# A change to a kernel

A Trainium2 kernel in raw Bass. Each change is traced through the code before it is run; then its result is given, and at the end why.

## The inputs

From the reference program:

~~~python
D_MODEL = 1024
BATCH = 1
SEQ = 256
DEPTH = 1
D_MIX = 2 * D_MODEL
EPS = 1e-6
NEG_INF = -1e30
ATT_WIDTH = D_MIX // 4
ATT_HEAD_DIM = 64
ATT_HEADS = ATT_WIDTH // ATT_HEAD_DIM
MOBA_BLOCK = 256
MOBA_TOPK = 3
MOBA_Q_CHUNK = 32
SSM_WIDTH = D_MIX // 2
SSM_HEAD_DIM = 64
SSM_HEADS = SSM_WIDTH // SSM_HEAD_DIM
SSM_GROUPS = 2
SSM_STATE = 128
SSM_CONV = 4
SSM_CHUNK = 128
SSM_CONV_DIM = SSM_WIDTH + 2 * SSM_GROUPS * SSM_STATE
MLSTM_WIDTH = D_MIX // 4
MLSTM_HEAD_DIM = 128
MLSTM_HEADS = MLSTM_WIDTH // MLSTM_HEAD_DIM
MLSTM_CONV = 4
MLSTM_CHUNK = 128
FFN_HIDDEN = 11 * D_MODEL // 4
FFN_CONV = 3
PROJ_SIZES = (ATT_WIDTH, ATT_WIDTH, ATT_WIDTH,
              SSM_WIDTH, SSM_CONV_DIM, SSM_HEADS,
              2 * MLSTM_WIDTH, MLSTM_WIDTH, MLSTM_WIDTH,
              MLSTM_HEADS, MLSTM_HEADS)
P_IN = sum(PROJ_SIZES)
kernel_name = "hybrid_moba_ssd_mlstm_convglu"
~~~

The reference program's inputs, by name, type and shape:

~~~text
x: float32 [1, 256, 1024]
norm1_w: float32 [1, 1024]
w_in: float32 [1, 1024, 6168]
q_norm_w: float32 [1, 64]
k_norm_w: float32 [1, 64]
ssm_conv_w: float32 [1, 4, 1536]
ssm_conv_b: float32 [1, 1536]
ssm_dt_bias: float32 [1, 16]
ssm_a_log: float32 [1, 16]
ssm_d: float32 [1, 16]
ssm_norm_w: float32 [1, 1024]
mlstm_conv_w: float32 [1, 4, 1024]
mlstm_conv_b: float32 [1, 1024]
mlstm_i_bias: float32 [1, 4]
mlstm_f_bias: float32 [1, 4]
mlstm_norm_w: float32 [1, 512]
w_out: float32 [1, 2048, 1024]
norm2_w: float32 [1, 1024]
ffn_w_up: float32 [1, 1024, 5632]
ffn_conv_w: float32 [1, 3, 2816]
ffn_conv_b: float32 [1, 2816]
ffn_w_down: float32 [1, 2816, 1024]
~~~

## The kernel

This version passes the check below. Parts that the changes do not touch are left out, as marked.

~~~python
from contextlib import ExitStack
import concourse.bass as bass
from concourse import mybir
F32 = mybir.dt.float32
F32R = mybir.dt.float32r
ACT = mybir.ActivationFunctionType
ALU = mybir.AluOpType
AX = mybir.AxisListType
P = 128
EPS = 1e-6
NEG = -1e30
def columns(D, SH):
    AW, SW = D // 2, D
    MW = D // 2
# ... lines 15 to 17 left out
    o_mqk = o_dt + SH
    o_mv = o_mqk + 2 * MW
    o_mo = o_mv + MW
    o_if = o_mo + MW
    GC = 512
    groups = [o_xbc, o_xbc + GC, o_xbc + 2 * GC, o_mqk, o_mqk + GC, o_mv, 0, AW, o_mo, 2 * AW, o_z, o_z + GC]
# ... lines 24 to 31 stand in the diff
    SW = D
    SH, NG = SW // 64, 2
    MW = D // 2
    MH = MW // P
    FH = A["w_down"].shape[0] * 2
    FC = FH // P
    FJ = FC // 2
    GC = 512
# ... lines 40 to 42 left out
    assert (T, D, SH, AH, MH) == (256, 1024, 16, 8, 4) and FC % 2 == 0 and FJ % 2 == 1
    GROUPS, _, _ = columns(D, SH)
# ... lines 45 to 47 left out
    U_FFN = U_OUT + len(OUT_PAIRS)
    POOL_UNITS = (4, 6, 8, 10, 12)
    NR = 3
    with ExitStack() as ctx:
        def sb(name, shape, dt=F32):
            return ctx.enter_context(nc.sbuf_tensor(name, shape, dt))
# ... lines 54 to 60 stand in the diff
        hT_hi, hT_lo = hT[:, :, 0, :], hT[:, :, 1, :]
        mixT_hi = sb("mixT_hi", [P, 8, T], F32R)
        mixT_lo = sb("mixT_lo", [P, 8, T], F32R)
        xn = sb("xn", [P, NT, D])
        stat = sb("stat", [P, 40])
        par = sb("par", [P, P + 4 * FC + 2 + 4 + SH])
        ident = sb("ident", [P, P])
        cmask = sb("cmask", [P, 384])
        ones = sb("ones", [P, P])
        gr = sb("gr", [P, 2, T])
        rbc = sb("rbc", [P, T])
        rdiag = sb("rdiag", [P, NT, P])
        epsc = sb("epsc", [P, 1])
        expa = sb("expa", [16, 1])
        ld = sb("ld", [16, T])
        mrow = sb("mrow", [4, T])
        mstart = sb("mstart", [4, 1])
        cols = sb("cols", [P, 6 * 16 + 5 * 4])
        sums = sb("sums", [P, AH, 8])
        sums2 = sb("sums2", [P, 2, NT * AH])
        vaug = sb("vaug", [P, NT, MH, VA])
        mqkT = sb("mqkT", [P, 8, T])
        acc = sb("acc", [P, 2, 2, T])
        junk = acc[:, :, :, :].rearrange("p a b t -> p (a b t)")
        xbcT = sb("xbcT", [P, 12, T])
        qkT = xbcT
        v_att = xbcT[:, 8:12, :].rearrange("p c t -> p (c t)").rearrange("p (c n) -> p c n", c=NT)
        so_b = sb("so_b", [P, 1024])
        so = so_b[:, :].rearrange("p (c n) -> p c n", c=NT)
        seg_b = sb("seg_b", [P, 2048])
        seg = seg_b[:, :].rearrange("p (a h c l) -> p a c h l", a=2, c=NT, h=4)
        w24 = seg_b[:, 2 * P:2 * P + KD * 68].rearrange("p (k n) -> p k n", k=KD)
        pr = seg_b[:, 0:5 * 384].rearrange("p (a n) -> p a n", a=5)
        xdt_b = sb("xdt_b", [P, 2048])
# ... lines 95 to 97 left out
        sz_b = sb("sz_b", [P, 2048])
# ... lines 99 to 103 left out
        xw_b = sb("xw_b", [P, 1056])
        ktok = xw_b[:, 0:512].rearrange("p (h e) -> p h e", h=MH)
        Cst = xw_b[:, 512:512 + MH * VA].rearrange("p (h e) -> p h e", h=MH)
        Wm_b = sb("Wm_b", [P, NT * MH * VA])
        Wm = Wm_b[:, 0:1024].rearrange("p (h c t) -> p h c t", h=MH, c=NT)
        w24hi, w24lo = (m[:, :, :].rearrange("p c t -> p (c t)")[:, 0:KD * 68].rearrange("p (k n) -> p k n", k=KD)
                        for m in (mixT_hi, mixT_lo))
        nu = Wm_b[:, :].rearrange("p (c h e) -> p c h e", c=NT, h=MH)
        st_b = sb("st_b", [P, 1024])
# ... lines 113 to 116 left out
        cb_b = sb("cb_b", [P, 512])
        cbT = cb_b[:, :].rearrange("p (g c l) -> p g c l", g=NG, c=NT)
        glu = cb_b[:, :].rearrange("p (i t) -> p i t", i=2)
        btok = sb("btok", [P, NG, P])
        gT_hi = mixT_hi[:, 0:4, :].rearrange("p (a i) t -> p a i t", a=2)
        gT_lo = mixT_lo[:, 0:4, :].rearrange("p (a i) t -> p a i t", a=2)
        pj = [ctx.enter_context(nc.psum_tensor(f"pj{i}", [P, 1024], F32)) for i in range(2)]
        mx = [ctx.enter_context(nc.psum_tensor(f"mx{i}", [P, 1024], F32)) for i in range(2)]
        bank = [mx[0][:, 0:512], mx[0][:, 512:1024], mx[1][:, 0:512], mx[1][:, 512:1024]]
        four = mx[1][:, :].rearrange("p (b x) -> p b x", b=2)[:, :, 0:2 * VA] \
            .rearrange("p b (h e) -> p b h e", e=VA)[:, :, :, 0:P + 1]
        def four_of(ap):
# ... lines 129 to 141 stand in the diff
            seg_exp seg_masked mt_ready y_ps y_added
            kt_ps ktok_ready sc_ps sw_ready cst_ps cst_copied num0_ps nu_part int1_ps int1_done num1_ps
            h_ready mnorm_sq mnorm_ssq mnorm_rt ml_rows mlT_ps mlT_hi mlT_lo
            qk_sq qk_ms qk_rt qk_rows qkT_ps qk_normed s_ps p_masked p_exp p_scaled pT_ps pT_copied o_ps att_hi att_lo
            yg_ready yg_ssq yg_ms yg_rt ssm_rows ssmT_ps ssmT_hi ssmT_lo
            x2_ps x2_ready ssq2 ms2 rt2 r2_ready rdiag_ready rbc_ps rbc_ready h2_ps h2_hi h2_lo gscaled
# ... lines 148 to 159 stand in the diff
            return A["w_up"][bass.ds(j * (2 * P) + half * P, P), :]
        def down_unit(j):
            return A["w_down"][bass.ds(j * P, P), :]
        def step_unit(i, c):
            return i * 3 + (U_FFN + 2 + c)
        def step_slot(c):
            return (U_FFN + 2 + c) % NR
        def landed(u):
            return 16 * (u // NR + (1 if u % NR else 0))
# ... lines 169 to 172 left out
        def high(h, part):
            return pj[h][:, :].rearrange("p (j x) -> p j x", j=2)[:, :, part * T:(part + 1) * T]
        def ffn_steps(eng, step):
            step(0, 0, first=True)
            with eng.Fori(0, (FJ - 3) // 2) as m:
                step(m * 2 + 1, 1)
                step(m * 2 + 2, 0)
# ... lines 180 to 187 stand in the diff
                eng.wait_ge(s.lo_pool, POOL_UNITS.index(u) + 1)
            elif isinstance(u, int):
                eng.wait_ge(s.lo_done, u - 1 - sum(v < u for v in POOL_UNITS))
            else:
                eng.wait_ge(s.lo_done, u + (-1 - len(POOL_UNITS)))
# ... lines 193 to 195 left out
        def _(sp):
            def slot_free(u):
                if not isinstance(u, int) or u >= NR:
                    lo_ready(sp, u - NR)
            def keep_rows():
                sp.wait_ge(s.rows_mx, 1)
                sp.dma_start(ld_rows.ap().rearrange("o (r t) -> (o r) t", t=T), ld[:, :]).then_inc(s.rows_kept, 16)
                sp.dma_start(m_rows_d.ap().rearrange("o (r t) -> (o r) t", t=T), mrow[:, :]).then_inc(s.rows_kept, 16)
            def spread_m():
                sp.wait_ge(s.rows_kept, 32)
                sp.dma_start(Wm_b[:, 0:1024], m_rows_d.ap().to_broadcast([P, MH * T])).then_inc(s.mb_spread, 16)
            def spread_ld(j):
                if j >= 2:
                    sp.wait_ge(s.y_ps, j - 1)
                sp.dma_start(seg_b[:, (j % 2) * 1024:(j % 2 + 1) * 1024],
# ... lines 211 to 226 stand in the diff
                slot_free(U_OUT + i)
                sp.dma_start(wraw[:, (U_OUT + i) % NR, :], out_unit(i)).then_inc(wdma[(U_OUT + i) % NR], 16)
            def load_up(u, slot, j, half):
                slot_free(u)
                sp.dma_start(wraw[:, slot, :], up_unit(j, half)).then_inc(wdma[slot], 16)
            def load_down(u, slot, j):
                slot_free(u)
                sp.dma_start(wraw[:, slot, :], down_unit(j)).then_inc(wdma[slot], 16)
            for half in range(2):
                load_up(U_FFN + half, (U_FFN + half) % NR, 0, half)
            with sp.Fori(0, FJ - 1) as i:
# ... lines 238 to 241 left out
            sp.wait_ge(s.res_ready, 2)
            sp.dma_start(out[0, 0:P, :], x_sb[:, 0, :]).then_inc(s.out_done, 16)
            for half in range(2):
                cs = slice(half * 512, (half + 1) * 512)
                sp.wait_ge(s.res_ready, 3 + half)
                sp.dma_start(out[0, P:T, cs], x_sb[:, 1, cs]).then_inc(s.out_done, 16)
            sp.wait_ge(s.out_done, 16 * 3)
        NCONST = 9
        @block.gpsimd
        def _(pool):
            n = [0]
            def const(ins):
# ... lines 254 to 264 stand in the diff
                                     pattern=[[-1, P]], channel_multiplier=1))
            const(pool.affine_select(out=cmask[:, P:384], in_=cmask[:, P:384], compare_op=ALU.is_ge, fill=NEG, base=P,
# ... lines 267 to 277 stand in the diff
            nc.gpsimd.tensor_tensor(w24lo, w24, w24hi.bitcast(F32), ALU.subtract).then_inc(s.w24_lo, 1)
            def split(u):
                pool.wait_ge(s.hi_done, hi_count(u))
                nc.gpsimd.tensor_tensor(wlo[:, u % NR, :], wraw[:, u % NR, :], whi[:, u % NR, :].bitcast(F32),
                                        ALU.subtract).then_inc(s.lo_pool, 1)
# ... lines 283 to 301 left out
        def _(act):
            def split(u, slot=None, count=None):
                if slot is None:
                    slot, count = u % NR, landed(u)
                act.wait_ge(wdma[slot], count)
                if not isinstance(u, int) or u >= NR:
                    act.wait_ge(s.unit_done, u - NR + 1)
                nc.scalar.copy(whi[:, slot, :], wraw[:, slot, :]).then_inc(s.hi_done, 1)
            def row_norm(ready, ssq, ms, rt, col, between=None):
                for t in range(NT):
# ... lines 312 to 314 left out
                    nc.scalar.activation(junk, x_sb[:, t, :], ACT.Square,
# ... lines 316 to 319 left out
            def transposed_hi(ps_sem, hi_sem, dst, pcol, banks, only=None):
                for b in range(banks) if only is None else [only]:
                    act.wait_ge(ps_sem, b + 1)
                    for i in range(2):
                        c = 2 * b + i
                        nc.scalar.activation(dst[:, c, :], bank[b][:, i * T:(i + 1) * T], ACT.Copy,
                                             scale=par[:, pcol + c:pcol + c + 1]).then_inc(hi_sem, 1)
            def group_computed(g):
                act.wait_ge(s.unit_done, 2 * g + 2)
            def conv_params(g, b, i, tap):
                c = (g - 3 if g >= 3 else g) * 4 + 2 * b + i
                return (p_mcw + 8 * tap + c, p_mcb + c) if g >= 3 else (p_scw + 12 * tap + c, p_scb + c)
            def conv_base(g, b):
# ... lines 333 to 335 left out
                for i in range(2):
                    w, bias = conv_params(g, b, i, 3)
                    k = 2 * b + i
                    nc.scalar.activation(acc[:, b, i, :], pj[g % 2][:, k * T:(k + 1) * T], ACT.Identity,
                                         bias=par[:, bias:bias + 1], scale=par[:, w:w + 1]).then_inc(s.conv_base, 1)
            def conv_act(g, b):
                act.wait_ge(s.conv_done, 2 * g + b + 1)
                c = (g - 3 if g >= 3 else g) * 4 + 2 * b
# ... lines 344 to 349 stand in the diff
                act.wait_ge(s.rows_v, 1)
                nc.scalar.activation(r_l, r_v, ACT.Ln).then_inc(s.rows_l, 1)
            def rows_exps():
                act.wait_ge(s.rows_mx, 1)
                nc.scalar.activation(r_dec[:, 0:P], ld[:, 0:P], ACT.Exp, bias=ld[:, P - 1:P], scale=-1.0).then_inc(s.rows_ex, 1)
                nc.scalar.activation(r_dec[:, P:T], ld[:, P:T], ACT.Exp).then_inc(s.rows_ex, 1)
                nc.scalar.activation(r_enm, r_enm, ACT.Exp, scale=-1.0).then_inc(s.rows_ex, 1)
                nc.scalar.activation(r_wi[:, P:T], mrow[:, P:T], ACT.Exp, bias=mstart[:, 0:1], scale=-1.0).then_inc(s.rows_ex, 1)
            def w_exp():
                act.wait_ge(s.mb_spread, 16)
                act.wait_ge(s.cols_ready, 3)
                for h in range(MH):
                    for c in range(NT):
                        nc.scalar.activation(Wm[:, h, c, :], Wm[:, h, c, :], ACT.Exp, scale=-1.0,
# ... lines 364 to 377 left out
            def mv_copy():
                group_computed(G_MV)
                nc.scalar.copy(vaug[:, :, :, 0:P],
                               pj[G_MV % 2][:, :].rearrange("p (c h d) -> p c h d", c=NT, h=MH)).then_inc(s.mv_ready, 1)
# ... lines 382 to 387 left out
            def qk_square(g):
                group_computed(g)
                nc.scalar.activation(qk_rows[:, g - G_AQ, :], pj[g % 2][:, :], ACT.Square).then_inc(s.qk_sq, 1)
# ... lines 391 to 394 left out
            def qk_evac(i):
                act.wait_ge(s.qkT_ps, i + 1)
                nc.scalar.activation(qkT[:, 4 * i:4 * i + 4, :], mx[0][:, :].rearrange("p (c t) -> p c t", c=4), ACT.Copy,
                                     scale=par[:, p_qn + i:p_qn + i + 1]).then_inc(s.qk_normed, 1)
            def av_copy():
                group_computed(G_AV)
                nc.scalar.copy(v_att, pj[G_AV % 2][:, :].rearrange("p (c n) -> p c n", c=NT)).then_inc(s.av_ready, 1)
            def mo_evac():
                group_computed(G_MO)
                nc.scalar.activation(so, pj[G_MO % 2][:, :].rearrange("p (c n) -> p c n", c=NT), ACT.Sigmoid).then_inc(s.mo_ready, 1)
# ... lines 405 to 491 left out
            at(23, transposed_hi, s.mlT_ps, s.mlT_hi, mixT_hi[:, 4:8, :], p_mn, 2)
            at(23, p_exp, 6)
            at(23, p_exp, 7)
            first_at(25, att_hi, 2)
            first_at(26, att_hi, 3)
            at(24, pT_copy, 6)
            at(24, pT_copy, 7)
            at(25, y_norm)
# ... lines 500 to 527 stand in the diff
                for job, args in first_jobs.get(u, []):
                    job(*args)
                split(u + 2)
                for job, args in jobs.get(u, []):
                    job(*args)
            def x2_square(half, t):
                act.wait_ge(s.x2_ready, 2 * half + t + 1)
                cs = slice(half * 512, (half + 1) * 512)
                nc.scalar.activation(xn[:, t, cs], x_sb[:, t, cs], ACT.Square,
                                     accum_out=stat[:, 32 + 2 * half + t:33 + 2 * half + t]).then_inc(s.ssq2, 1)
            def x2_hi(half):
                for b in (2 * half, 2 * half + 1):
                    act.wait_ge(s.h2_ps, b + 1)
                    for i in range(2):
                        c = 2 * b + i
                        nc.scalar.activation(hT_hi[:, c, :], bank[b][:, i * T:(i + 1) * T], ACT.Copy,
                                             scale=par[:, p_n2 + c:p_n2 + c + 1]).then_inc(s.h2_hi, 1)
# ... lines 545 to 553 left out
            def low_copy(i, h):
                act.wait_ge(s.unit_done, up_count(i, h))
                nc.scalar.copy(low[:, h, :, :], high(h, 1)).then_inc(s.low_copied, 1)
            def gate_base(i, b):
                act.wait_ge(s.gscaled, i + 1)
                for k in range(2):
                    nc.scalar.activation(acc[:, 0, k, :], gr[:, k, :], ACT.Identity,
                                         bias=par[:, bass.ds(i * 2 + (p_fcb + k), 1)],
                                         scale=par[:, bass.ds(i * 2 + (p_fcw + 2 * FC + k), 1)]).then_inc(s.gbase, 1)
            def last_gate(i, b):
                for k in range(2):
# ... lines 565 to 567 left out
                    nc.scalar.activation(acc[:, 0, k, :], gr[:, k, :], ACT.Identity,
                                         bias=par[:, p_fcb + 2 * i + k:p_fcb + 2 * i + k + 1],
                                         scale=par[:, p_fcw + 2 * FC + 2 * i + k:p_fcw + 2 * FC + 2 * i + k + 1]).then_inc(s.gbase, 1)
# ... lines 571 to 603 left out
        def _(dve):
# ... lines 605 to 615 left out
            def split(u, slot=None):
# ... lines 617 to 620 left out
                dve.wait_ge(s.hi_done, hi_count(u))
                nc.vector.tensor_tensor(wlo[:, slot, :], wraw[:, slot, :], whi[:, slot, :].bitcast(F32),
                                        ALU.subtract).then_inc(s.lo_done, 1)
            def row_norm(ssq, ms, rt, rows, col, before=None):
                for t in range(NT):
# ... lines 626 to 629 left out
                    nc.vector.tensor_scalar(r, stat[:, col + t:col + t + 1], 1.0 / D, EPS, ALU.mult, ALU.add).then_inc(ms, 1)
                    dve.wait_ge(rt, t + 1)
                    link(nc.vector.reciprocal(r, r))
                    nc.vector.tensor_scalar(xn[:, t, :], x_sb[:, t, :], r, None, ALU.mult).then_inc(rows, 1)
            def transposed_lo(hi_sem, lo_sem, dst_hi, dst_lo, pcol, banks, only=None):
                for b in range(banks) if only is None else [only]:
                    dve.wait_ge(hi_sem, 2 * b + 2)
                    for i in range(2):
                        c = 2 * b + i
                        nc.vector.scalar_tensor_tensor(out=dst_lo[:, c, :], in0=bank[b][:, i * T:(i + 1) * T],
                                                       scalar=par[:, pcol + c:pcol + c + 1], in1=dst_hi[:, c, :].bitcast(F32),
                                                       op0=ALU.mult, op1=ALU.subtract).then_inc(lo_sem, 1)
            def rows_softplus():
                dve.wait_ge(s.small_ps, 1)
# ... lines 644 to 692 left out
            def xs_evac(c, half):
                dve.wait_ge(s.xs_ps, 2 * c + half + 1)
                ps = bank[2 * c + half].rearrange("p (h d) -> p h d", h=8)
                cs = slice(half * GC, (half + 1) * GC)
# ... lines 697 to 702 left out
                nc.vector.tensor_tensor(of(xdt[:, c, cs]), ps, heads(cols[:, d:d + 8], 64), ALU.mult).then_inc(s.xs_done, 1)
            def inter_evac():
                dve.wait_ge(s.inter_ps, 1)
                for g in range(NG):
                    cs = slice(g * GC, (g + 1) * GC)
# ... lines 708 to 711 left out
                nc.vector.tensor_tensor(xn[:, 1, :], xn[:, 1, :], xw_b[:, 0:1024], ALU.add).then_inc(s.inter_done, 1)
# ... lines 713 to 795 left out
            def att_lo(r):
                dve.wait_ge(s.att_hi, r + 1)
                nc.vector.tensor_tensor(mixT_lo[:, r, :], bank[3][:, 0:T], mixT_hi[:, r, :].bitcast(F32),
                                        ALU.subtract).then_inc(s.att_lo, 1)
            def y_gate():
                dve.wait_ge(s.y_added, 4)
                dve.wait_ge(s.z_ready, 2 * NT)
                for c in range(NT):
                    nc.vector.tensor_tensor(xn[:, c, :], xn[:, c, :], sz[:, c, :], ALU.mult).then_inc(s.yg_ready, 1)
# ... lines 805 to 858 left out
            for r in (2, 3):
                first_at(23 + r, att_lo, r)
            at(23, transposed_lo, s.mlT_hi, s.mlT_lo, mixT_hi[:, 4:8, :], mixT_lo[:, 4:8, :], p_mn, 2)
            at(23, p_scale, 6)
            at(23, p_scale, 7)
# ... lines 864 to 895 stand in the diff
                split(u + 2)
                for job, args in jobs.get(u, []):
                    job(*args)
            def add_mix(half, t):
                if half and t:
                    dve.wait_ge(s.unit_done, U_FFN)
                else:
                    dve.wait_ge(s.x2_ps, 2 * half + t + 1)
                cs = slice(half * 512, (half + 1) * 512)
                nc.vector.tensor_tensor(x_sb[:, t, cs], x_sb[:, t, cs], pj[t][:, cs], ALU.add).then_inc(s.x2_ready, 1)
            def x2_lo(half):
                for b in (2 * half, 2 * half + 1):
                    dve.wait_ge(s.h2_hi, 2 * b + 2)
                    for i in range(2):
                        c = 2 * b + i
                        nc.vector.scalar_tensor_tensor(out=hT_lo[:, c, :], in0=bank[b][:, i * T:(i + 1) * T],
                                                       scalar=par[:, p_n2 + c:p_n2 + c + 1], in1=hT_hi[:, c, :].bitcast(F32),
                                                       op0=ALU.mult, op1=ALU.subtract).then_inc(s.h2_lo, 1)
            def x2_ms():
                dve.wait_ge(s.ssq2, 4)
                link(nc.vector.tensor_tensor(stat[:, 36:38], stat[:, 32:34], stat[:, 34:36], ALU.add))
                nc.vector.tensor_scalar(stat[:, 36:38], stat[:, 36:38], 1.0 / D, EPS, ALU.mult, ALU.add).then_inc(s.ms2, 1)
            def x2_root():
# ... lines 919 to 921 left out
                for t in range(NT):
                    nc.vector.tensor_scalar(rdiag[:, t, :], ident[:, :], stat[:, 38 + t:39 + t], None, ALU.mult).then_inc(s.rdiag_ready, 1)
# ... lines 924 to 959 left out
            def gate_lo(i, b):
                dve.wait_ge(s.ghi, i + 1)
                nc.vector.tensor_tensor(gT_lo[:, b, :, :], glu, gT_hi[:, b, :, :].bitcast(F32), ALU.subtract).then_inc(s.glo, 1)
# ... lines 963 to 984 left out
            for k in range(2):
# ... lines 986 to 991 left out
                for back in (1, 2):
# ... lines 993 to 995 left out
                    ins = nc.vector.scalar_tensor_tensor(out=acc[:, 0, k, back:T], in0=gr[:, k, 0:T - back], scalar=par[:, w:w + 1],
# ... lines 997 to 1001 left out
                nc.vector.tensor_tensor(gT_lo[:, b, k, :], glu[:, k, :], gT_hi[:, b, k, :].bitcast(F32), ALU.subtract).then_inc(s.glo, 1)
            for k in range(2 * NT):
                dve.wait_ge(s.last_ps, k + 1)
                t, cs = k // 2, slice(k % 2 * 512, (k % 2 + 1) * 512)
                nc.vector.scalar_tensor_tensor(out=x_sb[:, t, cs], in0=mx[t][:, cs], scalar=stat[:, 38 + t:39 + t], in1=x_sb[:, t, cs],
                                               op0=ALU.mult, op1=ALU.add).then_inc(s.res_ready, 1)
        @block.tensor
        def _(pe):
            def products(ps, a_hi, a_lo, b_hi, b_lo, start, stop, shared=False):
                pe_mm = nc.tensor.matmul
                pe_mm(ps, a_hi, b_hi, start=start, stop=False, skip_group_check=shared)
                pe_mm(ps, a_hi, b_lo, start=False, stop=False, skip_group_check=shared)
                return pe_mm(ps, a_lo, b_hi, start=False, stop=stop, skip_group_check=shared)
            def channels_first(ps, slot, half, turned=None, pieces=None, between=None):
                for k in range(4):
                    kk = half * 4 + k
                    if k == 2 and between:
# ... lines 1019 to 1029 stand in the diff
                        ins = products(ps[:, c * T:(c + 1) * T], whi[:, slot, w], wlo[:, slot, w], hT_hi[:, kk, :], hT_lo[:, kk, :],
                                       kk == 0 and c % 2 == 0, kk == KD - 1, shared=True)
                return ins
            def tokens_first(ps, slot, half):
                for k in range(4):
                    kk = half * 4 + k
                    w = slice(k * 512, (k + 1) * 512)
                    for t in range(NT):
                        q = slice(t * P, (t + 1) * P)
                        ins = products(ps[:, t * 512:(t + 1) * 512], hT_hi[:, kk, q], hT_lo[:, kk, q],
                                       whi[:, slot, w], wlo[:, slot, w], kk == 0, kk == KD - 1)
                return ins
            def rows_times_pair(dst, a_hi, a_lo, slot, first, last, ready=None, z_read=False):
                for k in range(2):
                    if ready:
                        ready(k)
                    for t in range(NT):
                        if z_read and k == 0:
                            pe.wait_ge(s.z_ready, NT * (t + 1))
                        q = slice(t * P, (t + 1) * P)
                        for half in range(2):
                            w = slice(k * 1024 + half * 512, k * 1024 + (half + 1) * 512)
                            ins = products(dst[t][:, half * 512:(half + 1) * 512], a_hi[k][:, q], a_lo[k][:, q],
                                           whi[:, slot, w], wlo[:, slot, w], first and k == 0, last and k == 1)
                return ins
            def transpose(dst, src, k=P):
# ... lines 1056 to 1070 stand in the diff
                    pe.wait_ge(s.lo_T, k + 1)
                    ins = products(bank[0][0:68, 0:T], w24hi[:, k, :], w24lo[:, k, :],
                                   hT_hi[:, k, :], hT_lo[:, k, :], k == 0, k == KD - 1)
                ins.then_inc(s.small_ps, 1)
            def cols_turn():
                pe.wait_ge(s.rows_sc, 1)
                pe.wait_ge(s.rows_ex, 4)
                lo, hi = slice(0, P), slice(P, T)
# ... lines 1079 to 1093 left out
            def bc():
                pe.wait_ge(s.conv_act, 6)
                pe.wait_ge(s.xs_done, 2)
                for g in range(NG):
                    for c in range(NT):
                        q = slice(c * P, (c + 1) * P)
                        k = 2 * g + c
                        ins = mm(bank[0][:, k * P:(k + 1) * P], xbcT[:, 8 + g, q], xbcT[:, 10 + g, q])
# ... lines 1102 to 1105 left out
            def state():
                pe.wait_ge(s.bc_copied, 2)
                pe.wait_ge(s.xs_done, 4)
                for g in range(NG):
                    ins = mm(bank[2 + g], btok[:, g, :], xw_b[:, g * GC:(g + 1) * GC])
                ins.then_inc(s.st_ps, 1)
            def inter():
                pe.wait_ge(s.st_copied, 1)
                for g in range(NG):
                    ins = mm(bank[2 + g], xbcT[:, 10 + g, P:T], Sst[:, g, :])
# ... lines 1116 to 1173 left out
            def s_out(h):
# ... lines 1175 to 1180 left out
                mm(bank[h % 2][:, P:384], q[:, P:T], k).then_inc(s.s_ps, 1)
# ... lines 1182 to 1190 left out
            def o_out(h):
# ... lines 1192 to 1197 left out
                mm(o[:, P:T], v_att[:, 1, 64 * h:64 * h + 64], pT[:, h % 4, T:384], False, True).then_inc(s.o_ps, 1)
# ... lines 1199 to 1206 left out
            def ssm_turn():
# ... lines 1208 to 1210 left out
                turn_rows(s.ssm_rows, s.ssmT_ps)
# ... lines 1212 to 1234 left out
            for r in range(5):
# ... lines 1236 to 1242 left out
                    at(21 + r, o_out, 2 * r - 1)
                if r < 4:
                    at(21 + r, pT_out, 2 * r + 1)
                if r == 1:
                    at(22, s_out, 6)
# ... lines 1248 to 1255 stand in the diff
                g, half = divmod(u, 2)
                if half == 0 and g >= 2:
                    pe.wait_ge(*read_by[g - 2])
# ... lines 1259 to 1266 stand in the diff
                    job(*args)
            def mix(kc):
                if 4 <= kc < 12:
                    return hT_hi[:, kc - 4, :], hT_lo[:, kc - 4, :]
                c = kc if kc < 4 else kc - 8
                return mixT_hi[:, c, :], mixT_lo[:, c, :]
            def mix_ready(kc):
                if kc < 4:
                    pe.wait_ge(s.att_lo, kc + 1)
                elif kc < 12:
# ... lines 1277 to 1279 left out
            for i, kc in enumerate(OUT_PAIRS[:-1]):
# ... lines 1281 to 1283 left out
                rows_times_pair(pj, [a for a, _ in parts], [b for _, b in parts], u % NR, i == 0, False,
                                lambda k: mix_ready(kc + k), i == 0).then_inc(s.unit_done, 1)
                for job, args in jobs.get(u, []):
                    job(*args)
            def last_pair(half, t):
                kc, u = OUT_PAIRS[-1], U_FFN - 1
                for k in range(2):
                    a_hi, a_lo = mix(kc + k)
                    w = slice(k * 1024 + half * 512, k * 1024 + (half + 1) * 512)
                    ins = products(pj[t][:, half * 512:(half + 1) * 512], a_hi[:, t * P:(t + 1) * P], a_lo[:, t * P:(t + 1) * P],
                                   whi[:, u % NR, w], wlo[:, u % NR, w], False, k == 1)
                return ins
            def x2_turn(half):
                for t in range(NT):
                    pe.wait_ge(s.x2_ready, 2 * half + t + 1)
                    for c in range(4 * half, 4 * half + 4):
                        ins = transpose(bank[c // 2][:, (c % 2) * T + t * P:(c % 2) * T + (t + 1) * P], x_sb[:, t, c * P:(c + 1) * P])
                        if t == NT - 1 and c % 2:
                            ins.then_inc(s.h2_ps, 1)
            def spread_r():
                pe.wait_ge(s.rdiag_ready, NT)
                for t in range(NT):
                    ins = mm(bank[0][:, t * P:(t + 1) * P], ones[:, :], rdiag[:, t, :])
# ... lines 1307 to 1313 left out
            last_pair(1, 1).then_inc(s.unit_done, 1)
            def down(i, b, slot, unit, first=False, last=False):
# ... lines 1316 to 1319 left out
                rows_times_pair(mx, [gT_hi[:, b, k, :] for k in range(2)], [gT_lo[:, b, k, :] for k in range(2)],
                                slot, first, last).then_inc(s.unit_done, 1)
            def up(h, slot, ks, turned=None):
                for k in ks:
                    if turned:
                        pe.wait_ge(turned, k + 1)
                    for j in range(2):
                        w = slice(k * 256 + j * P, k * 256 + (j + 1) * P)
                        ps = pj[h][:, j * 512:(j + 1) * 512]
# ... lines 1329 to 1341 left out
            up(0, U_FFN % NR, rest, s.h2_lo).then_inc(s.unit_done, 1)
            spread_r()
            up(1, (U_FFN + 1) % NR, rest).then_inc(s.unit_done, 1)
            def step(i, b, first=False, last=False):
                for h in range(2):
                    pe.wait_ge(s.summed, i * 2 + (h + 1))
                    lo_ready(pe, step_unit(i, h))
                    up(h, step_slot(h), range(KD)).then_inc(s.unit_done, 1)
# ... lines 1350 to 1353 left out
            for k in range(2):
                pe.wait_ge(s.glo, FJ + k)
                for t in range(NT):
                    q = slice(t * P, (t + 1) * P)
                    for half in range(2):
                        w = slice(k * 1024 + half * 512, k * 1024 + (half + 1) * 512)
                        ins = products(mx[t][:, half * 512:(half + 1) * 512], gT_hi[:, b, k, q], gT_lo[:, b, k, q],
                                       whi[:, slot, w], wlo[:, slot, w], False, k == 1)
                        if k:
                            ins.then_inc(s.last_ps, 1)
def laid_out(inputs):
    import numpy as np
    x = np.ascontiguousarray(inputs["x"])
    D = x.shape[2]
    KD = D // P
    SH = inputs["ssm_d"].shape[1]
    groups, o_dt, o_if = columns(D, SH)
    w_in, w_out = np.asarray(inputs["w_in"])[0], np.asarray(inputs["w_out"])[0]
    w_up, w_down = np.asarray(inputs["ffn_w_up"])[0], np.asarray(inputs["ffn_w_down"])[0]
    FH = w_down.shape[0]
    FC = FH // P
    def rows_to_lines(w, k):
        n = w.shape[0] // (k * P)
        return w.reshape(n, k, P, w.shape[1]).transpose(0, 2, 1, 3).reshape(n * P, k * w.shape[1])
    up = [np.concatenate([w_up[:, j * P:(j + 1) * P], w_up[:, FH + j * P:FH + (j + 1) * P]], axis=1) for j in range(FC)]
    w24 = np.zeros((P, KD, 68), np.float32)
    for c, n, o in ((0, SH, o_dt), (32, 4, o_if + 4), (64, 4, o_if)):
        w24[:, :, c:c + n] = w_in[:, o:o + n].reshape(KD, P, n).transpose(1, 0, 2)
    par = np.zeros((P, P + 4 * FC + 2 + 4 + SH), np.float32)
    col = 0
    for name in ("norm1_w", "norm2_w", "ssm_conv_w", "ssm_conv_b", "mlstm_conv_w", "mlstm_conv_b", "mlstm_norm_w", "ssm_norm_w",
                 "ffn_conv_w", "ffn_conv_b"):
        v = np.asarray(inputs[name]).reshape(-1, P)
        par[:, col:col + v.shape[0]] = v.transpose(1, 0)
        col += v.shape[0]
    for name in ("q_norm_w", "k_norm_w"):
        v = np.asarray(inputs[name])[0]
        par[0:64, col], par[64:128, col] = v, v
        col += 1
    for i, (name, r) in enumerate((("ssm_dt_bias", 0), ("mlstm_f_bias", 0), ("mlstm_i_bias", 64), ("ssm_a_log", 0))):
        v = np.asarray(inputs[name])[0]
# ... lines 1395 to 1403 stand in the diff
        "w_up": np.concatenate([rows_to_lines(w, KD) for w in up]),
        "w_down": rows_to_lines(w_down, 2),
    }
def kernel(**inputs):
    import numpy as _np
# ... lines 1409 to 1413 left out
    for name, laid in laid_out(inputs).items():
        a = _np.ascontiguousarray(laid)
        arrays[f"in_{name}"] = a
        args[name] = nc.dram_tensor(f"in_{name}", a.shape, _mybir.dt.from_np(a.dtype), kind="ExternalInput").ap()
    shape = inputs["x"].shape
    result = nc.dram_tensor("out_x", shape, _mybir.dt.from_np(_np.dtype("float32")), kind="ExternalOutput").ap()
# ... lines 1420 to 1422 left out
~~~

## The check

Each version is built for the chip and then run in the instruction-level simulator with its race detector on. The run must end, and the outputs must be finite and agree with the reference within bounds. A version can fail by a data race, a semaphore race, a deadlock, NaN or inf, wrong values, a read of memory that it has not written, or a refusal by the build. The simulator fills memory that was never written with NaN and refuses most reads of bytes that still belong to an earlier tile. The race detector takes semaphore waits and drains, with what follows from them, as order. Queue order serves between TensorE's matmuls and transposes, except in the row-tile case below; on another engine it does not order a compute instruction's write after an earlier compute instruction's read, whatever the distance. It also counts as data races, when nothing orders them, two engines on one PSUM bank and 32-partition quadrant, reads included; two matmuls from different row tiles of one tiling mode into one bank and quadrant; and two Pool instructions in which different Q7 cores both read or both write the same 16 partitions, the cores being counted from each operand's start partition. A wait on an engine's compute instruction covers its earlier compute instructions. Most reads of SBUF or PSUM bytes last written under another tensor's name are refused, padding included.

## Change 1, to the kernel above

~~~diff
--- before.py
+++ after.py
@@ -24,8 +24,8 @@
     return groups, o_dt, o_if
 OUT_PAIRS = [0, 12, 14, 2, 4, 6, 8, 10]
 def build(nc, A, out):
-    _, T, D = A["x"].shape
-    NT = T // P
+    NT = out.shape[1] // P
+    T, D = NT * P, A["x"].shape[1] // NT
     KD = D // P
     AW, DH = D // 2, 64
     AH = AW // DH
@@ -54,7 +54,9 @@
         def sem(name):
             return ctx.enter_context(nc.semaphore(name))
         x_sb = sb("x_sb", [P, NT, D])
-        wraw = sb("wraw", [P, NR, 2048])
+        w_b = sb("w_b", [P, KD + NR * 2048])
+        wraw = w_b[:, KD:].rearrange("p (r n) -> p r n", r=NR)
+        n1 = w_b[:, 0:KD]
         whi = sb("whi", [P, NR, 2048], F32R)
         wlo = sb("wlo", [P, NR, 2048], F32R)
         hT = sb("hT", [P, KD, 2, T], F32R)
@@ -129,13 +131,13 @@
             return ap.rearrange("p (b h) e -> p b h e", b=2)[:, :, :, 0:P + 1]
         C_DT, C_LD, C_DTE, C_EL = (0, 16), (32, 48), 64, 80
         C_G, C_ENM, C_WI = (96, 100), (104, 108), 112
-        p_n1, p_n2, p_scw, p_scb, p_mcw, p_mcb, p_mn, p_sn = 0, 8, 16, 64, 76, 108, 116, 120
+        _, p_n2, p_scw, p_scb, p_mcw, p_mcb, p_mn, p_sn = 0, 8, 16, 64, 76, 108, 116, 120
         p_fcw, p_fcb, p_qn = P, P + 3 * FC, P + 4 * FC
         p_b3 = p_qn + 2
         p_D = p_b3 + 4
         bias3, Dbc = par[:, p_b3:p_b3 + 4], par[:, p_D:p_D + SH]
-        names = """x_in0 x_in1 par_in w24_in consts wdma0 wdma1 wdma2 hi_done lo_done lo_pool unit_done
-            w0_in0 w0_in1 w0_in2 w0_in3 w0_hi w0_lo0 w0_lo w1_hi w1_lo ssq1_0 ssq1_1 rt1 xn_rows hT_ps hi_T lo_T w24_hi w24_lo small_ps
+        names = """x_in par_in w24_in consts wdma0 wdma1 wdma2 hi_done lo_done lo_pool unit_done
+            w0_in0 w0_in1 w0_hi w0_lo w1_hi w1_lo ssq1_0 ssq1_1 rt1 rd1_ready hT_ps hi_T lo_T w24_hi w24_lo small_ps
             rows_abs rows_e rows_v rows_l expa_r rows_mx rows_kept mb_spread ldb_even ldb_odd rows_ex rows_sc cols_ps cols_ready
             w_exp w_sel vec conv_base conv_done conv_act mv_ready mo_ready av_ready z_ready
             xs_ps xs_done bc_ps bc_copied st_ps st_copied inter_ps inter_read inter_done
@@ -148,12 +150,12 @@
             low_copied summed gbase gtap gconv gact gprod ghi glo last_ps res_ready out_done""".split()
         s = type("Signals", (), {name: sem(name) for name in names})
         wdma = [s.wdma0, s.wdma1, s.wdma2]
-        w0_in = [s.w0_in0, s.w0_in1, s.w0_in2, s.w0_in3]
+        w0_in = [s.w0_in0, s.w0_in1]
         ld_rows = nc.dram_tensor("ld_rows", [1, SH * T], F32)
         m_rows_d = nc.dram_tensor("m_rows_d", [1, MH * T], F32)
         block = ctx.enter_context(nc.Block())
         def in_unit(u):
-            return A["w_in"][u * P:(u + 1) * P, :]
+            return A["w_in"][(u - 1) * P:u * P, :]
         def out_unit(i):
             return A["w_out"][i * P:(i + 1) * P, :]
         def up_unit(j, half):
@@ -180,8 +182,7 @@
             step(FJ - 2, (FJ - 2) % 2, last=True)
         def lo_ready(eng, u):
             if isinstance(u, int) and u == 0:
-                eng.wait_ge(s.w0_lo0, 1)
-                eng.wait_ge(s.w0_lo, 3)
+                eng.wait_ge(s.w0_lo, 4)
             elif isinstance(u, int) and u == 1:
                 eng.wait_ge(s.w1_lo, 4)
             elif isinstance(u, int) and u in POOL_UNITS:
@@ -211,16 +212,15 @@
                              ld_rows.ap()[:, j * 1024:(j + 1) * 1024].to_broadcast([P, 4 * T])).then_inc((s.ldb_even, s.ldb_odd)[j % 2], 16)
             rows_jobs = {8: [(keep_rows, ())], 9: [(spread_m, ())], 10: [(spread_ld, (0,)), (spread_ld, (1,))],
                          18: [(spread_ld, (2,))], 20: [(spread_ld, (3,))]}
-            sp.dma_start(x_sb[:, 0, :], A["x"][0, 0:P, :]).then_inc(s.x_in0, 16)
-            sp.dma_start(x_sb[:, 1, :], A["x"][0, P:T, :]).then_inc(s.x_in1, 16)
-            for k in range(4):
-                sp.dma_start(wraw[:, 0, k * 512:(k + 1) * 512], in_unit(0)[:, k * 512:(k + 1) * 512]).then_inc(w0_in[k], 16)
-                if k == 0:
-                    sp.dma_start(par[:, :], A["par"][:, :]).then_inc(s.par_in, 16)
+            sp.dma_start(x_sb[:, :, :].rearrange("p c n -> p (c n)"), A["x"][:, :]).then_inc(s.x_in, 16)
+            sp.dma_start(w_b[:, 0:KD + 1024], A["w0a"][:, :]).then_inc(s.w0_in0, 16)
+            sp.dma_start(w_b[:, KD + 1024:KD + 2048], A["w0b"][:, :]).then_inc(s.w0_in1, 16)
             sp.dma_start(w24, A["w24"].rearrange("p (k n) -> p k n", k=KD)).then_inc(s.w24_in, 16)
             for u in range(1, U_OUT):
                 slot_free(u)
                 sp.dma_start(wraw[:, u % NR, :], in_unit(u)).then_inc(wdma[u % NR], 16)
+                if u == 1:
+                    sp.dma_start(par[:, :], A["par"][:, :]).then_inc(s.par_in, 16)
                 for job, args in rows_jobs.get(u, []):
                     job(*args)
             for i in range(len(OUT_PAIRS)):
@@ -254,11 +254,11 @@
                 n[0] += 1
                 ins.then_inc(s.consts, 1)
                 pool.wait_ge(s.consts, n[0])
+            const(pool.memset(ones[:, :], 1.0))
             const(pool.memset(epsc[:, :], EPS))
             const(pool.memset(ident[:, :], 0.0))
             const(pool.affine_select(out=ident[:, :], in_=ident[:, :], compare_op=ALU.not_equal, fill=1.0, base=0,
                                      pattern=[[-1, P]], channel_multiplier=1))
-            const(pool.memset(ones[:, :], 1.0))
             const(pool.memset(vaug[:, :, :, P:VA], 1.0))
             const(pool.memset(cmask[:, :], 0.0))
             const(pool.affine_select(out=cmask[:, 0:P], in_=cmask[:, 0:P], compare_op=ALU.is_ge, fill=NEG, base=0,
@@ -267,11 +267,6 @@
                                      pattern=[[-1, T]], channel_multiplier=1))
             const(pool.memset(mrow[:, :], 0.0))
             assert n[0] == NCONST
-            pool.wait_ge(s.xn_rows, 3)
-            for k in range(1, 4):
-                cs = slice(k * 512, (k + 1) * 512)
-                pool.wait_ge(s.w0_hi, k + 1)
-                nc.gpsimd.tensor_tensor(wlo[:, 0, cs], wraw[:, 0, cs], whi[:, 0, cs].bitcast(F32), ALU.subtract).then_inc(s.w0_lo, 1)
             pool.wait_ge(s.w24_in, 16)
             pool.tensor_copy(w24hi, w24).then_inc(s.w24_hi, 1)
             pool.wait_ge(s.w24_hi, 1)
@@ -344,6 +339,7 @@
                 nc.scalar.activation((mqkT if g >= 3 else xbcT)[:, c:c + 2, :], acc[:, b, :, :], ACT.Silu).then_inc(s.conv_act, 1)
             def rows_softplus():
                 nc.scalar.preload_act_table_set("natural_log_exp_and_others")
+                act.wait_ge(s.par_in, 16)
                 act.wait_ge(s.rows_abs, 1)
                 nc.scalar.activation(r_e, r_e, ACT.Exp, scale=-1.0).then_inc(s.rows_e, 1)
                 nc.scalar.activation(expa[:, :], bias3[0:16, 3:4], ACT.Exp).then_inc(s.expa_r, 1)
@@ -500,28 +496,33 @@
             at(27, transposed_hi, s.ssmT_ps, s.ssmT_hi, hT_hi, p_sn, 4)
             def piece_hi(u, k):
                 if u == 0:
-                    act.wait_ge(w0_in[k], 16)
+                    act.wait_ge(w0_in[k // 2], 16)
                 else:
                     act.wait_ge(s.wdma1, 16)
                 cs = slice(k * 512, (k + 1) * 512)
                 nc.scalar.copy(whi[:, u, cs], wraw[:, u, cs]).then_inc((s.w0_hi, s.w1_hi)[u], 1)
+            def h_hi(b):
+                act.wait_ge(s.hT_ps, b + 1)
+                for c in (2 * b, 2 * b + 1):
+                    nc.scalar.activation(hT_hi[:, c, :], bank[b][:, c % 2 * T:(c % 2 + 1) * T], ACT.Copy,
+                                         scale=n1[:, c:c + 1]).then_inc(s.hi_T, 1)
             nc.scalar.preload_act_table(ACT.Sqrt)
-            act.wait_ge(s.consts, 1)
-            act.wait_ge(s.x_in0, 16)
+            act.wait_ge(s.consts, 2)
+            act.wait_ge(s.x_in, 16)
             nc.scalar.activation(junk, x_sb[:, 0, :], ACT.Square, accum_out=stat[:, 0:1]).then_inc(s.ssq1_0, 1)
             for t in range(NT):
                 act.wait_ge((s.ssq1_0, s.ssq1_1)[t], 1)
                 nc.scalar.activation(stat[:, 2 + t:3 + t], stat[:, t:t + 1], ACT.Sqrt, bias=epsc[:, 0:1], scale=1.0 / D).then_inc(s.rt1, 1)
             piece_hi(0, 0)
-            act.wait_ge(s.par_in, 16)
+            h_hi(0)
             piece_hi(0, 1)
-            for b in range(4):
-                transposed_hi(s.hT_ps, s.hi_T, hT_hi, p_n1, 4, b)
-                if b < 2:
-                    piece_hi(0, 2 + b)
-                if b == 2:
-                    piece_hi(1, 0)
-                    piece_hi(1, 1)
+            h_hi(1)
+            piece_hi(0, 2)
+            piece_hi(0, 3)
+            h_hi(2)
+            piece_hi(1, 0)
+            piece_hi(1, 1)
+            h_hi(3)
             piece_hi(1, 2)
             piece_hi(1, 3)
             for u in range(U_FFN - 1):
@@ -864,32 +865,38 @@
             at(24, y_gate)
             at(25, y_scale)
             at(27, transposed_lo, s.ssmT_hi, s.ssmT_lo, hT_hi, hT_lo, p_sn, 4)
-            def piece_lo(k):
+            def piece_lo(u, k):
                 cs = slice(k * 512, (k + 1) * 512)
-                dve.wait_ge(s.w1_hi, k + 1)
-                nc.vector.tensor_tensor(wlo[:, 1, cs], wraw[:, 1, cs], whi[:, 1, cs].bitcast(F32), ALU.subtract).then_inc(s.w1_lo, 1)
-            dve.wait_ge(s.x_in1, 16)
+                dve.wait_ge((s.w0_hi, s.w1_hi)[u], k + 1)
+                nc.vector.tensor_tensor(wlo[:, u, cs], wraw[:, u, cs], whi[:, u, cs].bitcast(F32),
+                                        ALU.subtract).then_inc((s.w0_lo, s.w1_lo)[u], 1)
+            def h_lo(b):
+                dve.wait_ge(s.hi_T, 2 * b + 2)
+                for c in (2 * b, 2 * b + 1):
+                    nc.vector.scalar_tensor_tensor(out=hT_lo[:, c, :], in0=bank[b][:, c % 2 * T:(c % 2 + 1) * T], scalar=n1[:, c:c + 1],
+                                                   in1=hT_hi[:, c, :].bitcast(F32), op0=ALU.mult, op1=ALU.subtract).then_inc(s.lo_T, 1)
+            dve.wait_ge(s.x_in, 16)
             nc.vector.scalar_tensor_tensor(out=xn[:, 1, :], in0=x_sb[:, 1, :], scalar=1.0, in1=x_sb[:, 1, :], op0=ALU.mult,
                                            op1=ALU.mult, accum_out=stat[:, 1:2]).then_inc(s.ssq1_1, 1)
-            dve.wait_ge(s.x_in0, 16)
+            dve.wait_ge(s.consts, 4)
             for t in range(NT):
                 r = stat[:, 2 + t:3 + t]
                 dve.wait_ge(s.rt1, t + 1)
-                if t == 1:
-                    dve.wait_ge(s.ssq1_1, 1)
                 link(nc.vector.reciprocal(r, r))
-                for cs in ((slice(0, D),), (slice(0, D // 2), slice(D // 2, D)))[t]:
-                    nc.vector.tensor_scalar(xn[:, t, cs], x_sb[:, t, cs], r, None, ALU.mult).then_inc(s.xn_rows, 1)
-            dve.wait_ge(s.w0_hi, 1)
-            nc.vector.tensor_tensor(wlo[:, 0, 0:512], wraw[:, 0, 0:512], whi[:, 0, 0:512].bitcast(F32), ALU.subtract).then_inc(s.w0_lo0, 1)
+                nc.vector.tensor_scalar(rdiag[:, t, :], ident[:, :], r, None, ALU.mult).then_inc(s.rd1_ready, 1)
+            piece_lo(0, 0)
+            h_lo(0)
+            piece_lo(0, 1)
+            h_lo(1)
+            piece_lo(0, 2)
+            piece_lo(0, 3)
+            h_lo(2)
+            piece_lo(1, 0)
+            piece_lo(1, 1)
+            h_lo(3)
+            piece_lo(1, 2)
+            piece_lo(1, 3)
             dve.wait_ge(s.par_in, 16)
-            for b in range(4):
-                transposed_lo(s.hi_T, s.lo_T, hT_hi, hT_lo, p_n1, 4, b)
-                if b == 2:
-                    piece_lo(0)
-                    piece_lo(1)
-            piece_lo(2)
-            piece_lo(3)
             for u in range(U_FFN - 1):
                 for job, args in first_jobs.get(u, []):
                     job(*args)
@@ -1019,11 +1026,7 @@
                         between()
                     if turned:
                         pe.wait_ge(turned, kk + 1)
-                    if pieces is s.w0_lo and k == 0:
-                        pe.wait_ge(s.w0_lo0, 1)
-                    elif pieces is s.w0_lo:
-                        pe.wait_ge(s.w0_lo, k)
-                    elif pieces:
+                    if pieces:
                         pe.wait_ge(pieces, k + 1)
                     for c in range(4):
                         w = slice(k * 512 + c * P, k * 512 + (c + 1) * P)
@@ -1056,15 +1059,40 @@
                 return nc.tensor.transpose(dst, src, ident[0:k, 0:k])
             def mm(dst, a, b, start=True, stop=True):
                 return nc.tensor.matmul(dst, a, b, start=start, stop=stop)
-            def turn_rows(rows_sem, ps_sem, halves=False):
+            def turn_rows(rows_sem, ps_sem):
                 for t in range(NT):
                     pe.wait_ge(rows_sem, t + 1)
                     for c in range(KD):
-                        if halves and t == NT - 1 and c == KD // 2:
-                            pe.wait_ge(rows_sem, t + 2)
                         ins = transpose(bank[c // 2][:, (c % 2) * T + t * P:(c % 2) * T + (t + 1) * P], xn[:, t, c * P:(c + 1) * P])
                         if t == NT - 1 and c % 2:
                             ins.then_inc(ps_sem, 1)
+            def turn_scaled(b):
+                for c in (2 * b, 2 * b + 1):
+                    for t in range(NT):
+                        if b == 0:
+                            pe.wait_ge(s.rd1_ready, t + 1)
+                        ins = mm(bank[b][:, (c % 2) * T + t * P:(c % 2) * T + (t + 1) * P], x_sb[:, t, c * P:(c + 1) * P], rdiag[:, t, :])
+                ins.then_inc(s.hT_ps, 1)
+            def first_unit(ps):
+                for k in range(4):
+                    if k == 1:
+                        turn_scaled(2)
+                    if k == 2:
+                        turn_scaled(3)
+                    pe.wait_ge(s.hi_T, k + 1)
+                    pe.wait_ge(s.w0_hi, k + 1)
+                    for c in range(4):
+                        nc.tensor.matmul(ps[:, c * T:(c + 1) * T], whi[:, 0, k * 512 + c * P:k * 512 + (c + 1) * P], hT_hi[:, k, :],
+                                         start=k == 0 and c % 2 == 0, stop=False, skip_group_check=True)
+                    pe.wait_ge(s.w0_lo, k + 1)
+                    for c in range(4):
+                        nc.tensor.matmul(ps[:, c * T:(c + 1) * T], wlo[:, 0, k * 512 + c * P:k * 512 + (c + 1) * P], hT_hi[:, k, :],
+                                         start=False, stop=False, skip_group_check=True)
+                    pe.wait_ge(s.lo_T, k + 1)
+                    for c in range(4):
+                        ins = nc.tensor.matmul(ps[:, c * T:(c + 1) * T], whi[:, 0, k * 512 + c * P:k * 512 + (c + 1) * P], hT_lo[:, k, :],
+                                               start=False, stop=False, skip_group_check=True)
+                return ins
             def small_proj():
                 pe.wait_ge(s.w24_lo, 1)
                 for k in range(KD):
@@ -1248,8 +1276,11 @@
                     at(22, s_out, 7)
             at(23, ml_turn)
             at(26, ssm_turn)
-            pe.wait_ge(s.consts, 3)
-            turn_rows(s.xn_rows, s.hT_ps, True)
+            pe.wait_ge(s.consts, 1)
+            for _ in range(28):
+                mm(bank[3][:, 0:P], ones[:, :], ones[:, :])
+            turn_scaled(0)
+            turn_scaled(1)
             read_by = [(s.conv_done, 2 * g + 2) for g in range(NCONV)] + [
                 (s.mv_ready, 1), (s.qk_rows, 1), (s.qk_rows, 2), (s.mo_ready, 1), (s.av_ready, 1)]
             for u in range(U_OUT):
@@ -1259,8 +1290,10 @@
                 if u >= 2:
                     lo_ready(pe, u)
                 kind = channels_first if g < NCONV else tokens_first
-                if g == 0:
-                    channels_first(pj[0], u, half, s.lo_T, (s.w0_lo, s.w1_lo)[u]).then_inc(s.unit_done, 1)
+                if u == 0:
+                    first_unit(pj[0]).then_inc(s.unit_done, 1)
+                elif u == 1:
+                    channels_first(pj[0], u, half, s.lo_T, s.w1_lo).then_inc(s.unit_done, 1)
                 else:
                     kind(pj[g % 2], u % NR, half).then_inc(s.unit_done, 1)
                 for job, args in jobs.get(u, []):
@@ -1395,9 +1428,12 @@
         par[r:r + v.shape[0], col + i] = v
     col += 4
     par[:, col:col + SH] = np.asarray(inputs["ssm_d"])
+    w_rows = np.concatenate([rows_to_lines(w_in[:, o:o + 512], 4) for o in groups])
     return {
-        "x": x,
-        "w_in": np.concatenate([rows_to_lines(w_in[:, o:o + 512], 4) for o in groups]),
+        "x": x[0].reshape(-1, P, D).transpose(1, 0, 2).reshape(P, -1),
+        "w0a": np.concatenate([np.asarray(inputs["norm1_w"]).reshape(KD, P).transpose(1, 0), w_rows[0:P, 0:1024]], axis=1),
+        "w0b": w_rows[0:P, 1024:2048],
+        "w_in": w_rows[P:],
         "w24": w24.reshape(P, KD * 68),
         "par": par,
         "w_out": np.concatenate([rows_to_lines(w_out[kc * P:(kc + 2) * P, :], 2) for kc in OUT_PAIRS]),
~~~

### Trace

1. The diff, in order.
- build: `NT` from `out.shape[1]`, `T` from `NT`, `D` from the re-laid `x`.
- `wraw` becomes a view of `w_b` [128, 8+6144]; `n1 = w_b[:, 0:KD]`.
- Semaphores: `x_in`, two `w0_in`, `rd1_ready`; `x_in0/1`, `w0_lo0`, `xn_rows` go.
- `in_unit` shifts by one; `lo_ready(0)` waits `w0_lo` 4.
- SP: one x DMA, two unit-0 DMAs, `par` after unit 1.
- Pool: `ones` memset first; its unit-0 subtractions go.
- ACT: `par_in` wait moves into `rows_softplus`; `h_hi` added, order interleaved.
- DVE: rows no longer scaled in `xn`; `rdiag` built; `piece_lo`, `h_lo`.
- PE: 28 matmuls on `ones` into `bank[3]`, `turn_scaled`, `first_unit`.
- Host: `x`, `w0a`, `w0b`, `w_in` re-laid.

2. Shapes. `x` goes to [2,128,1024], transposed to [128,2,1024], flat [128,2048]. With out [1,256,1024], NT = 2, T = 256, D = 2048//2 = 1024; the assert holds. The x DMA's two sides are both [128,2048]. `w0a` is 8 + 1024 = 1032 columns, the width of `w_b[:, 0:KD + 1024]`; `w0b` fills 1032:2056. `wraw` slot 0 starts at column 8, so it holds unit 0's 2048 columns in order. `w_rows` has 12·2 units; `w_rows[P:]` begins at unit 1, and `in_unit(1)` reads rows 0:128, `in_unit(23)` rows 2816:2944. How lines 45 to 47 define `U_OUT` is left out. SBUF grows by 32 bytes per partition.

3. Are constants written before use? Order now: ones 1, epsc 2, ident memset 3, ident select 4, then vaug, three cmask, mrow: 9 = `NCONST`. ACT waits 2 before reading `epsc`. DVE waits 4 before reading `ident`. PE waits 1 and reads `ones`. PE formerly waited 3 for `ident`; later transposes read it, but PE has by then passed `rd1_ready`, which DVE increments after `dve.wait_ge(s.consts, 4)`. Covered.

4. Statistics. ACT squares row 0 after `x_in` 16 and increments `ssq1_0`; DVE squares row 1 into `xn[:, 1, :]`, `ssq1_1`. ACT's square roots wait each, `rt1` = 1, 2. DVE waits `rt1` t+1, takes the reciprocal through `link`, and writes `rdiag[:, t, :]`. The lost `ssq1_1` wait guarded a rewrite of `xn[:, 1, :]` that is gone; `rt1` 2 also follows ACT's wait on `ssq1_1`, so later DVE users of `xn` are after it.

5. `turn_scaled(b)`. The matmul is x_chunk.T @ diag(r), so element [channel, token] is x·r: the scaled transpose. c = 0,1 and t = 0,1 fill columns 0,128,256,384 of `bank[b]`, the whole bank. Each has start=True alone; the Trainium skill's PSUM page says the start clears bits, not data, so earlier quarters survive. `x_sb` is covered for PE by `rd1_ready`, since DVE waited `x_in`. Both operands are F32, as in `spread_r`. The last matmul increments `hT_ps`, value b+1, and the TensorE page states matmuls complete in program order, so one increment covers four.

6. Does the warm-up collide? It writes `bank[3]` cols 0:128 only on PE, full row tile, and nothing reads it; `turn_scaled(3)` overwrites from the same engine. No other engine touches `bank[3]` until `hT_ps` 4.

7. ACT and DVE on one bank: `h_hi(b)` reads `bank[b]` after `hT_ps` b+1; `h_lo(b)` waits `hi_T` 2b+2, thus both ACT reads are complete. Meanwhile PE writes `bank[2]`, `bank[3]` or `pj[0]`, different banks. `n1`: ACT passed `w0_in0` 16 in `piece_hi(0, 0)`; DVE inherits that through `w0_hi` and `hi_T`.

8. Deadlock by hand. ACT: piece 0, h_hi(0) (`hi_T` 2), piece 1, h_hi(1) (`hi_T` 4), pieces 2, 3, then h_hi(2) needing `hT_ps` 3. PE issues turn_scaled(2) at k=1, after k=0's waits `hi_T` 1, `w0_hi` 1, `w0_lo` 1, `lo_T` 1. DVE gives those from piece_lo(0,0) and h_lo(0), needing only `w0_hi` 1 and `hi_T` 2. turn_scaled(3) comes at k=2, after k=1's `lo_T` 2, `w0_lo` 2. k=3 needs 4 of each, given before h_lo(2). Unit 1 then waits `lo_T` 5..8 and `w1_lo` 1..4; ACT's w1 pieces need `wdma1` 16, DVE follows in the same order. No cycle.

9. Accumulation in `pj[0]`. At k=0, c=0 and c=2 start and clear their banks; c=1 and c=3 overwrite on clear bits. lo·hi and hi·lo add. Unit 1 starts at kk=4, so no new start; stop falls at kk=7. Three products per k, as before. `turn_scaled` starts are in other banks, so no bits of `pj[0]` are lost.

10. Slot 0 reuse. SP's unit 3 waits `w0_lo` 4, from DVE now for all four pieces, and each follows `w0_hi`. ACT's split(3) waits `unit_done` 1, and the later `wlo` writers wait `hi_done`. `wdma0` first counts unit 3, and `landed(3)` = 16. Unit 0 never used it.

11. Does `small_proj` write `bank[0]` too early? Its wait `lo_T` 1 alone would not cover h_lo's c=1 read. Even after unit 0, PE has passed `lo_T` 4, so bank 0's readers are done.

12. `par`. Who reads it before its DMA lands? `h_hi` and `h_lo` use `n1` instead. DVE waits `par_in` before its unit loop. ACT waits only within `rows_softplus`. `conv_base` reads `par[:, w:w + 1]` after unit_done 2, and that count does not carry `par_in`: PE gets there through `w1_lo`, which DVE increments before its `par_in` wait. If `conv_base(0, 0)` came before `rows_softplus` on ACT, it would read `par` ahead of ACT's `par_in` wait. ACT's job list (405 to 491) and lines 333 to 335 are left out. The explicit wait placed ahead of `rows_abs`, which itself would already carry `par_in` from DVE, fits `rows_softplus` being ACT's first reader. Printed lines do not show a failure.

13. Removed names: no printed reader of `xn_rows`, `w0_lo0`, `p_n1`, `x_in0` remains, and `turn_rows` is called without `halves`. Pool's dropped waits guarded only its dropped subtractions; `w24` has its own `w24_in` wait.

14. Weighing. No certain fault is printed. The riskiest new access is ACT's first `par` read, closed by `act.wait_ge(s.par_in, 16)` if `rows_softplus` precedes `conv_base`. The scaled transpose is closed by `rd1_ready` and `hT_ps`. The forecast is a pass.

Verdict before the run: it passes the check (chance of passing: 81 in 100).

### Result

The version passed the check.

## Why change 1 passed

A near version failed with a data race:

~~~text
PsumBankConflict: PSUM bank conflict (core 0): DVE READ(mx0) and the earlier Activation READ(mx0) both use PSUM bank 4, partitions 0-31, and nothing orders them: the earlier instruction is Activation instruction #6 and engine DVE is only synchronized with Activation instructions through #5.
Prior Instruction I-246 : ACT Activation out=[dt.float32r@hT_set+512:[[4096, 128], [1, 256]]] in=[dt.float32@mx0_set+256:[[1024, 128], [1, 256]], 0, dt.float32@w_b_set+1:[[6152, 128], [1, 1]], 0] func=ActivationFunctionType.Copy  update:S[hi_T]++1
[cut]
~~~

From that version to this one:

~~~diff
--- before.py
+++ after.py
@@ -872,6 +872,6 @@
                                         ALU.subtract).then_inc((s.w0_lo, s.w1_lo)[u], 1)
             def h_lo(b):
+                dve.wait_ge(s.hi_T, 2 * b + 2)
                 for c in (2 * b, 2 * b + 1):
-                    dve.wait_ge(s.hi_T, c + 1)
                     nc.vector.scalar_tensor_tensor(out=hT_lo[:, c, :], in0=bank[b][:, c % 2 * T:(c % 2 + 1) * T], scalar=n1[:, c:c + 1],
                                                    in1=hT_hi[:, c, :].bitcast(F32), op0=ALU.mult, op1=ALU.subtract).then_inc(s.lo_T, 1)
~~~

The change most easily breaks where ACT and DVE both read the same transposed bank. `h_hi(b)` issues two activations on `bank[b]`, for c = 2b and 2b+1, each incrementing `hi_T`; `h_lo(b)` then reads that whole bank in two halves. The columns are disjoint, but the check counts any two engines on one PSUM bank and quadrant, reads included, and the Trainium skill's PSUM page says ScalarE and VectorE reads collide on trn2 even at disjoint columns.

`dve.wait_ge(s.hi_T, 2 * b + 2)` before the loop makes both ACT reads finish first. The near version waited `c + 1` inside the loop: at b = 0, c = 0 it passed at `hi_T` 1. The message shows exactly this: DVE reads mx0 while the ACT copy from `mx0_set+256` with scale `w_b_set+1`, which is c = 1, is Activation #6, and DVE is synchronized only through #5. The old `transposed_lo` held the same line, `dve.wait_ge(hi_sem, 2 * b + 2)`.

On the producer side `hT_ps` is incremented by the last matmul of `turn_scaled(b)`, and the TensorE page states that matmuls complete in program order, so `h_hi(b)` starts only when PE has left the bank.

The trace in hindsight. Step 7 decided it: it took `hi_T` 2b+2 as completion of both ACT reads, the very line the near version lacks. One claim there is incomplete: "PE writes `bank[2]`, `bank[3]` or `pj[0]`". After `hT_ps` 1, PE also runs `turn_scaled(1)` into `bank[1]`; that is still another bank than the one being read. Step 14 ranked the first `par` read as riskiest, which the near run does not bear on. Steps 11 and 12 rest on left-out job lists: where `small_proj` and `conv_base` fall. The pass settles for this schedule that no `par` read on ACT precedes its order. The remaining counts recompute: 24 units, rows 2816:2944, 9 constants, 32 bytes.

To carry over. When a per-bank evacuation is rewritten so that two engines read one PSUM bank in pieces, check that the second engine's first wait counts every read the first engine makes of that bank, not only the piece with the same columns.
